# A change to a kernel

A Trainium2 kernel in Tile. Each change is traced through the code before it is run; then its result is given, and at the end why.

## The inputs

From the reference program:

~~~python
D_MODEL = 1024
BATCH = 1
SEQ = 512
DEPTH = 2
DEC_BATCH = 1
DEC_SEQ = 256
PAST_LEN = 128
GRID_W = 64
CHUNK = 128
SSD_HEADS = 8
SSD_HEADDIM = 64
SSD_WIDTH = SSD_HEADS * SSD_HEADDIM
SSD_GROUPS = 2
SSD_HPG = SSD_HEADS // SSD_GROUPS
SSD_STATE = 128
SSD_BC = SSD_GROUPS * SSD_STATE
SSD_XBC = SSD_WIDTH + 2 * SSD_BC
SSD_CONV = 5
RET_HEADS = 4
RET_QK = 64
RET_V = 128
RET_WIDTH = RET_HEADS * RET_V
ROPE_BASE = 10000.0
NA_HEADS = 8
NA_HEADDIM = 64
NA_WIDTH = NA_HEADS * NA_HEADDIM
NA_ROWS = 8
NA_COLS = 16
N_BRANCH = 3
BRANCH_WIDTH = 512
D_FF = 2816
FFN_CONV = 3
EPS = 1e-6
PROJ_SIZES = (SSD_WIDTH,
              SSD_XBC,
              2 * SSD_HEADS,
              RET_HEADS * RET_QK,
              RET_HEADS * RET_QK,
              RET_WIDTH,
              RET_WIDTH,
              NA_WIDTH,
              NA_WIDTH,
              NA_WIDTH,
              N_BRANCH * D_MODEL)
PROJ_TOTAL = sum(PROJ_SIZES)
~~~

The reference program's inputs, by name, type and shape:

~~~text
x_prompt: float32 [1, 512, 1024]
x_sample: float32 [1, 256, 1024]
norm_mix: float32 [2, 1024]
w_in: float32 [2, 1024, 7696]
gate_bias: float32 [2, 3072]
ssd_conv_w: float32 [2, 5, 1024]
ssd_conv_b: float32 [2, 1024]
ssd_dt_bias: float32 [2, 2, 8]
ssd_a_log: float32 [2, 2, 8]
ssd_d: float32 [2, 8]
ssd_norm: float32 [2, 512]
ret_theta: float32 [2, 2, 4]
na_rpb: float32 [2, 8, 15, 31]
w_branch: float32 [2, 3, 512, 1024]
w_out: float32 [2, 1024, 1024]
norm_ffn: float32 [2, 1024]
ffn_w_up: float32 [2, 1024, 5632]
ffn_conv_w: float32 [2, 3, 5632]
ffn_conv_b: float32 [2, 5632]
ffn_w_down: float32 [2, 2816, 1024]
norm_final: float32 [1024]
~~~

## The kernel

This version passes the check below. Parts that the changes do not touch are left out, as marked.

~~~python
import numpy as np
import concourse.bass as bass
import concourse.tile as tile
from concourse import mybir
F32 = mybir.dt.float32
F32R = mybir.dt.float32r
I32 = mybir.dt.int32
AF = mybir.ActivationFunctionType
OP = mybir.AluOpType
P = 128
D = 1024
NK = D // P
DEPTH = 2
TP = 512
TS = 256
T = TP + TS
NT = T // P
FF = 2816
NFF = FF // P
EPS = 1e-6
NEG = -1e30
ROWS_P = 8
GW = 64
XBC_TILES = (4, 5, 6, 7, 0, 1, 2, 3)
C_Z, C_XBC, C_DT, C_RQ, C_RV, C_RG = 0, 512, 1536, 1552, 2064, 2576
C_NQ, C_NK, C_NV, C_GATE = 3088, 3600, 4112, 4624
O_CW, O_CB, O_GB, O_DTB, O_AL, O_SD, O_TH, O_THP, O_FW, O_FB, O_SN = (
    0, 40, 48, 72, 88, 104, 112, 120, 124, 256, 300)
NPAR = 812
DOWN_GROUPS = tuple(tuple(range(a, b)) for a, b in zip((0, 3, 6, 9, 12, 15, 18), (3, 6, 9, 12, 15, 18, 22)))
TH = T // 2
def _ffn_order():
    ups = [f for g in DOWN_GROUPS for f in g]
    n = 0
    for g in DOWN_GROUPS:
        while n < min(g[-1] + 2, len(ups)):
            yield 0, ups[n]
            n += 1
        for f in g:
            yield 1, f
FFN_ORDER = tuple(_ffn_order())
def _fpiece(w, c0):
    return w[:, c0:c0 + P].reshape(NK, P, P).transpose(1, 0, 2).reshape(P, D)
def _pair(w, c0, c1):
    a, b = _fpiece(w, c0), _fpiece(w, c1)
    yield np.concatenate([a[:, :512], b[:, 512:]], 1)
    yield np.concatenate([b[:, :512], a[:, 512:]], 1)
def _tpieces(w, c0):
    for j in range(NK // 2):
        yield w[j * 2 * P:(j + 1) * 2 * P, c0:c0 + 512].reshape(2, P, 512).transpose(1, 0, 2).reshape(P, D)
def _na_bias(rpb):
    cols = np.arange(GW)
    start = np.clip(cols - 8, 0, GW - 16)
    L, H = rpb.shape[:2]
    padded = np.concatenate([rpb.reshape(L, H, -1), np.full((L, H, 1), NEG, rpb.dtype)], -1)
    none = padded.shape[-1] - 1
    out = np.full((6, P, 256), none, np.int64)
    for u in range(6):
        if u < 4:
            q = [(r, 16 * u + c) for r in range(8) for c in range(16)]
            blocks = [(0, 8), (8, 24), (24, 40), (40, 56), (56, 64)][u:u + 2]
            k = [(r, c) for a, b in blocks for r in range(8) for c in range(a, b)]
        else:
            q = [(r, c) for r in range(2 * (u - 4), 2 * (u - 4) + 2) for c in range(GW)]
            k = [(r, c) for r in range(4) for c in range(GW)]
        q, k = np.array(q), np.array(k)
        dr = k[None, :, 0] - q[:, None, 0] + 7
        dc = k[None, :, 1] - q[:, None, 1] + 15
        s = start[q[:, 1]][:, None]
        ok = (k[None, :, 1] >= s) & (k[None, :, 1] < s + 16)
        out[u, :, :len(k)] = np.where(ok, dr * 31 + np.clip(dc, 0, 30), none)
    b = padded[:, :, out]
    b = b.reshape(L, 4, 2, 6, P, 256).transpose(0, 3, 1, 4, 2, 5)
    return np.ascontiguousarray(b.reshape(L, 6, 4, P, 512))
def _params(i):
    L = DEPTH
    out = np.zeros((L, P, NPAR), np.float32)
    def feat(a, n):
        return a.reshape(n, P, -1).transpose(1, 0, 2).reshape(P, -1)
    for l in range(L):
        o = out[l]
        cw = i["ssd_conv_w"][l].T.reshape(8, P, 5)[list(XBC_TILES)]
        o[:, O_CW:O_CW + 40] = cw.transpose(1, 0, 2).reshape(P, 40)
        o[:, O_CB:O_CB + 8] = i["ssd_conv_b"][l].reshape(8, P)[list(XBC_TILES)].T
        o[:, O_GB:O_GB + 24] = feat(i["gate_bias"][l], 24)
        o[:, O_DTB:O_DTB + 16] = i["ssd_dt_bias"][l].reshape(1, 16)
        o[:, O_AL:O_AL + 16] = i["ssd_a_log"][l].reshape(1, 16)
        o[:, O_SD:O_SD + 8] = i["ssd_d"][l][None]
        o[:, O_TH:O_TH + 8] = i["ret_theta"][l].reshape(1, 8)
        th = i["ret_theta"][l]
        for s in range(2):
            o[s * 64:(s + 1) * 64, O_THP:O_THP + 4] = th[:, s::2].reshape(1, 4)
        o[:, O_FW:O_FW + 132] = feat(i["ffn_conv_w"][l].T, 44)
        o[:, O_FB:O_FB + 44] = feat(i["ffn_conv_b"][l], 44)
        o[:, O_SN:O_SN + 512] = i["ssd_norm"][l][None]
    return out
def layout(i):
    i = {k: np.asarray(v) for k, v in i.items()}
    wp, wz = [], []
    for l in range(DEPTH):
        w = i["w_in"][l]
        dz = np.concatenate([w[:, C_DT:C_DT + 16], w[:, C_Z:C_Z + 512]], 1)
        for s in range(2):
            for j in range(2):
                wz.append(dz[j * 512:(j + 1) * 512, s * 264:(s + 1) * 264]
                          .reshape(4, P, 264).transpose(1, 0, 2).reshape(P, 1056))
        for t in XBC_TILES:
            wp.append(_fpiece(w, C_XBC + t * P))
# ... lines 109 to 129 left out
    half = 32
    inv = np.float32(1.0) / (10000.0 ** (np.arange(half) / half)).astype(np.float32)
    ang = (np.arange(TP, dtype=np.float32)[:, None] * inv[None, :]).astype(np.float32)
    cs = np.stack([np.cos(ang), np.sin(ang)], 1).astype(np.float32)
    cs = cs.reshape(4, P, 64).transpose(1, 0, 2).reshape(P, 256)
# ... lines 135 to 143 left out
class Weights:
    SLOTS = 6
    def __init__(self, tc, pool, srcs, ahead_dma=3, ahead=2):
        self.nc, self.pool = tc.nc, pool
        self.srcs = srcs
        self.units = [(j, u) for j, s in enumerate(srcs) for u in range(4 if len(s) == 2 else 1)]
        self.raw, self.ready = {}, []
        self.nd = self.ns = self.ng = self.nf = 0
        self.ad, self.ahead = ahead_dma, ahead
        self.limit = len(self.units)
    def _dma(self):
        item = []
        for src, n in self.srcs[self.nd]:
            r = self.pool.tile([P, 1056], F32, name="wraw", tag="wraw", bufs=2)
            self.nc.sync.dma_start(r[:, :n], src)
            item.append(r[:, :n])
        self.raw[self.nd] = item
        self.nd += 1
    def _parts(self, r):
        n = r.shape[-1]
        hi = self.pool.tile([P, 1056], F32R, name="whi", tag="whi", bufs=self.SLOTS)
        lo = self.pool.tile([P, 1056], F32R, name="wlo", tag="wlo", bufs=self.SLOTS)
        self.nc.scalar.activation(hi[:, :n], r, AF.Copy)
        self.nc.vector.tensor_tensor(lo[:, :n], r, hi[:, :n].bitcast(F32), op=OP.subtract)
        self.ready.append((hi, lo))
        self.ns += 1
# ... lines 170 to 175 left out
        add = lambda o, x, y: self.nc.vector.tensor_tensor(o, x, y, op=OP.add)
# ... lines 177 to 192 left out
    def fill(self, ahead=None):
        n = min(self.limit, self.nf + self.SLOTS, self.ng + (ahead or self.ahead))
        while self.ns < n:
            self._split()
    def get(self, n=1):
        self.nf = self.ng
        self.ng += n
        while self.ns < self.ng:
            self._split()
        self.fill()
        return [self.ready.pop(0) for _ in range(n)]
    def free(self, n=1):
        self.nf += n
        self.fill(self.SLOTS)
class Side:
    def __init__(self):
        self.q = []
        self.acc = 0.0
    def add(self, gen):
        self.q.append(gen)
    def _one(self):
        while self.q:
            try:
                next(self.q[0])
                return True
            except StopIteration:
                self.q.pop(0)
        return False
    def pump(self, n):
        self.acc += n
        while self.acc >= 1.0:
            self.acc -= 1.0
            if not self._one():
                self.acc = 0.0
    def drain(self):
        while self._one():
            pass
def body(tc, nc, a, depth=DEPTH, dbg=None):
    from contextlib import ExitStack
    ctx = ExitStack()
    cst = ctx.enter_context(tc.tile_pool(name="cst", bufs=1))
    wpool = ctx.enter_context(tc.tile_pool(name="wts", bufs=1))
    base = ctx.enter_context(tc.tile_pool(name="base", bufs=1))
    dram = ctx.enter_context(tc.tile_pool(name="dram", bufs=1, space=bass.MemoryType.DRAM))
    psum = ctx.enter_context(tc.tile_pool(name="psum", bufs=8, space=bass.MemoryType.PSUM))
    mm = nc.tensor.matmul
    act, tt, stt, ts = (nc.scalar.activation, nc.vector.tensor_tensor,
                        nc.vector.scalar_tensor_tensor, nc.vector.tensor_scalar)
    BANKS = {"acc": 3, "mx": 2, "my": 2, "po": 1}
    turn = [0]
    def mxbank(name, tag=None):
        if tag is None:
            turn[0] ^= 1
            tag = ("mx", "my")[turn[0]]
        return psum.tile([P, 512], F32, name=name, tag=tag, bufs=BANKS[tag])
    jp = base.tile([P, 1024], I32, name="jp", tag="st4", bufs=2)[:, :P]
    nc.gpsimd.iota(jp, pattern=[[1, P]], base=0, channel_multiplier=-1)
    masks = {}
    for n, op in (("ident", OP.is_equal), ("U", OP.is_ge), ("Y", OP.is_le)):
        m = cst.tile([P, P], F32, name="mask" + n)
        ts(m, jp, 0.0, None, op0=op)
# ... lines 254 to 256 left out
    for n, op in (("V", OP.is_lt), ("W", OP.is_gt)):
        m = cst.tile([P, P], F32R, name="maskr" + n)
        ts(m, jp, 0.0, None, op0=op)
        maskr[n] = m
    mV, mW = (maskr[k].bitcast(F32) for k in ("V", "W"))
    ones = cst.tile([P, P], F32, name="ones")
    nc.vector.memset(ones, 1.0)
    coli = cst.tile([P, 1], I32, name="coli")
    nc.gpsimd.iota(coli, pattern=[[0, 1]], base=0, channel_multiplier=1)
    col = cst.tile([P, 2], F32, name="col")
    ts(col[:, 0:1], coli, -1.0, float(P - 1), op0=OP.mult, op1=OP.add)
    ts(col[:, 1:2], coli, 0.0, None, op0=OP.add)
    def tr(out, in_):
        nc.tensor.transpose(out, in_, ident)
    nhalf = cst.tile([P, 8], F32, name="nhalf")
    nc.vector.memset(nhalf, -0.5)
    rot = cst.tile([P, 4, 2, 32], F32, name="rot")
    hT = [cst.tile([P, NK, T], F32R, name="hTh"), cst.tile([P, NK, T], F32R, name="hTl")]
    E = [cst.tile([P, 3, 4, TH], F32R, name=n) for n in ("Eh", "El")]
    lo_, hi_ = slice(0, TH), slice(TH, T)
    R = {"11": [h[:, 0:4, lo_] for h in hT], "21": [h[:, 4:8, lo_] for h in hT],
# ... lines 278 to 290 left out
    W = Weights(tc, wpool, srcs)
    side = Side()
    def f_mm(acc, wh, wl, nk, r, parts=((0, TP), (TP, TS))):
        for c0, n in parts:
            for k in range(nk):
                o = acc[c0][:, :n]
                rh, rl = r[0][:, k, c0:c0 + n], r[1][:, k, c0:c0 + n]
                mm(o, wh[:, k, :], rh, start=(k == 0), stop=False)
                mm(o, wh[:, k, :], rl, start=False, stop=False)
                mm(o, wl[:, k, :], rh, start=False, stop=(k == nk - 1))
    def acc_tile():
        return {0: mxbank("acc", "acc"), TP: mxbank("acc", "acc")}
    RANGES = ((0, TP), (TP, TS))
    def f_job():
        (wh, wl), = W.get()
        v = lambda w: w[:, :D].rearrange("p (k c) -> p k c", c=P)
        acc = acc_tile()
        f_mm(acc, v(wh), v(wl), NK, hT)
        return acc
    def t_mm(o, t, ws, n, kper):
        ts_ = slice(t * P, (t + 1) * P)
        for k in range(NK):
            wh, wl = ws[k // kper]
            cs = slice((k % kper) * n, (k % kper) * n + n)
            mm(o, hT[0][:, k, ts_], wh[:, cs], start=(k == 0), stop=False)
            mm(o, hT[0][:, k, ts_], wl[:, cs], start=False, stop=False)
            mm(o, hT[1][:, k, ts_], wh[:, cs], start=False, stop=(k == NK - 1))
    def t_job(n, kper, evac, pump):
        ws = W.get(NK // kper)
        for t in range(NT):
            ps = mxbank("acc", "acc")
            t_mm(ps[:, :n], t, ws, n, kper)
            side.pump(pump)
            evac(t, ps)
    def split_to(dst, k0, k1, cols, ps, scale=None, eng=None):
        hi, lo = dst[0][:, k0:k1, cols], dst[1][:, k0:k1, cols]
        act(hi, ps, AF.Copy, scale=1.0 if scale is None else scale)
        if scale is None:
            tt(lo, ps, hi.bitcast(F32), op=OP.subtract)
        else:
            stt(lo, ps, scale, hi.bitcast(F32), op0=OP.mult, op1=OP.subtract)
    def st4(name):
        return base.tile([P, 1024], F32, name=name, tag="st4", bufs=2)
    def small(shape, name, bufs=4):
        return base.tile(shape, F32, name=name, tag="sm_" + name, bufs=bufs)
    def rstd_of(out, ssq, n, eps):
        w = out.shape[-1]
        nc.gpsimd.tensor_scalar(out, ssq, 1.0 / n, eps, op0=OP.mult, op1=OP.add)
        nc.gpsimd.tensor_tensor(out, out, nhalf[:, :w], op=OP.pow)
    def norm_rows(dst, x, gb):
        ssq = small([P, 1], "ssq")
        act(dst, x, AF.Square, accum_out=ssq)
        rs = small([P, 1], "rs")
        rstd_of(rs, ssq, D, EPS)
        stt(dst, x, rs, gb, op0=OP.mult, op1=OP.mult)
    f3 = lambda f: f[:, :512].rearrange("p (k c) -> p k c", c=P)
    def put(name, c, src):
        hi, lo = (r[:, :, c * P:(c + 1) * P] for r in R[name])
        act(hi, src, AF.Copy)
        tt(lo, src, hi.bitcast(F32), op=OP.subtract)
    kept = {}
    ORDER = (0, 3, 1, 4, 2, 5)
    def turned(xn, kind=None):
        for half in range(2):
            p3 = f3(mxbank("tp", kind))
            for k in range(4):
                tr(p3[:, k, :], xn[:, (half * 4 + k) * P:(half * 4 + k + 1) * P])
            yield p3
# ... lines 359 to 369 left out
        tt(t1, ps[0], f11, op=OP.subtract)
        put("t1", c, t1)
        put("22", c, ps[1])
        tt(t2, ps[1], t1, op=OP.subtract)
        return lambda: e_sums(c, f11, f21, t2)
    def e_sums(c, f11, f21, t2):
        put("t2", c, t2)
        tt(f21, f21, t2, op=OP.subtract)
        put("t4n", c, f21)
        tt(f11, f11, t2, op=OP.subtract)
        put("t3n", c, f11)
    def spill(t, xn, tile, f_scr, kind=None):
        for half, p3 in enumerate(turned(xn, kind)):
            put(("1", "2")[half] + ("1" if t < 3 else "2"), t % 3, p3)
            f = tile(half)
            act(f3(f), p3, AF.Copy)
            nc.sync.dma_start(f_scr[t, half], f[:, :512])
    def norm_then(step, t, x, gb, *args):
        xn = st4("xn")
        norm_rows(xn, x, gb)
        return lambda: step(t, xn, *args)
    def prod(bank, w, r, first):
        for k in range(4):
            o = bank[:, :TH]
            mm(o, w[0][:, k, :], r[0][:, k, :], start=first and k == 0, stop=False, skip_group_check=True)
            mm(o, w[0][:, k, :], r[1][:, k, :], start=False, stop=False, skip_group_check=True)
            mm(o, w[1][:, k, :], r[0][:, k, :], start=False, stop=k == 3, skip_group_check=True)
    def pair_products(v, g, tmp, done, vtag="acc", pump=0.0, first=None):
# ... lines 398 to 403 left out
        X = acc()
        prod(X, w["11"], R["11"], True)
        act(p1, X, AF.Copy)
        if first:
            first()
            Z = acc()
# ... lines 410 to 414 left out
            Y = acc()
# ... lines 416 to 418 left out
            V = acc(vtag)
# ... lines 420 to 430 left out
        Y = acc()
        prod(Y, w["s2"], R["t2"], True)
        tt(u, Y, p1, op=OP.subtract)
# ... lines 434 to 438 left out
        V = acc(vtag)
# ... lines 440 to 446 left out
        Z = acc()
# ... lines 448 to 452 left out
        def rest():
            prod(Z, w["s4n"], R["22"], False)
            stt(v[:, hi_], Z, -1.0, u, op0=OP.mult, op1=OP.subtract)
            W.free()
            side.pump(pump)
            done(0)
        late.append(rest)
    late = []
    def pending():
        while late:
            late.pop(0)()
    def load_gb(i):
        gb = base.tile([P, D], F32, name="gb", tag="gb", bufs=1)
        nc.sync.dma_start(gb, a["norms"][i])
        return gb
    x_scr = dram.tile([T, D], F32, name="x_scr")
    f_scrs = [dram.tile([NT, 2, P, 512], F32, name=f"f_scr{l}") for l in range(depth)]
    def bc(ap, shape):
        return ap.to_broadcast(shape)
    def layer(l, x_in, prev_x):
        last = l == depth - 1
        par = base.tile([P, NPAR], F32, name="par", tag="par", bufs=1)
# ... lines 475 to 478 left out
        m = mctx.enter_context(tc.tile_pool(name=f"mix{l}", bufs=1, reuse_waits="tile"))
        def mt(shape, name, tag, bufs, dt=F32):
            return m.tile(shape, dt, name=name, tag=tag, bufs=bufs)
        cwh = mt([P, 48], "cwh", "cwh", 1)
        ea = mt([P, 16], "ea", "ea", 1)
        gbh = base.tile([P, 24], F32, name="gbh", tag="gbh", bufs=1)
        def load_par():
            nc.sync.dma_start(par, a["par"][l])
            if l == 0:
                nc.sync.dma_start(rot.rearrange("p a b c -> p (a b c)"), a["rot"])
            ts(cwh, par[:, O_CW:O_CW + 48], 0.5, None, op0=OP.mult)
            ts(gbh, par[:, O_GB:O_GB + 24], 0.5, None, op0=OP.mult)
            act(ea, par[:, O_AL:O_AL + 16], AF.Exp)
        z_scr = dram.tile([T, 512], F32, name=f"z_scr{l}")
        xts = {}
        xbc_scr = dram.tile([8, P, T], F32, name=f"xbc_scr{l}")
        qk_scr = dram.tile([T, 512], F32, name=f"qk_scr{l}")
        rv_scr = dram.tile([T, 512], F32, name=f"rv_scr{l}")
        rg_scr = dram.tile([T, 512], F32, name=f"rg_scr{l}")
        nv_scr = dram.tile([T, 512], F32, name=f"nv_scr{l}")
        nq_scr = dram.tile([8, P, T], F32, name=f"nq_scr{l}")
        nk_scr = dram.tile([8, 192, T], F32, name=f"nk_scr{l}")
        gate_scr = dram.tile([24, P, T], F32, name=f"gate_scr{l}")
        t1_scr = dram.tile([3, P, 512], F32, name=f"t1_scr{l}")
        o_scr = [dram.tile([T, 512], F32, name=f"o_scr{l}_{b}") for b in range(3)]
        def silu2(dst, src):
            act(dst, src, AF.Tanh, scale=0.5)
            stt(dst, dst, 1.0, src, op0=OP.add, op1=OP.mult)
        def rows(scr, t):
            return scr[t * P:(t + 1) * P]
        dts = mt([P, NT, 16], "dts", "dts", 1)
        dtb = par[:, O_DTB:O_DTB + 16]
        def z_evac0(t, ps):
            tt(dts[:, t, :], ps[:, :16], dtb, op=OP.add)
            s = mt([P, 264], "zst", "cv", 6)
            silu2(s[:, :248], ps[:, 16:264])
            nc.sync.dma_start(rows(z_scr, t)[:, :248], s[:, :248])
        def z_evac1(t, ps):
            s = mt([P, 264], "zst", "cv", 6)
            silu2(s, ps[:, :264])
            nc.sync.dma_start(rows(z_scr, t)[:, 248:], s)
        def itile(i):
            return ip.tile([P, 512], F32, name="qt", tag="qt", bufs=6)
        if l == 0:
            gb = None
            ictx = ExitStack()
            ip = ictx.enter_context(tc.tile_pool(name="xin", bufs=1, reuse_waits="tile"))
            for t in ORDER[:2]:
                xts[t] = ip.tile([P, D], F32, name="xt", tag="xt", bufs=4)
# ... lines 528 to 531 left out
        for tp in range(NT // 2):
            pair = ORDER[2 * tp:2 * tp + 2]
            if l == 0:
                for t in pair:
                    if t not in xts:
                        xts[t] = ip.tile([P, D], F32, name="xt", tag="xt", bufs=4)
# ... lines 538 to 546 left out
        def rot_evac(t, ps):
# ... lines 548 to 560 left out
            nc.sync.dma_start(rows(qk_scr, t), out.rearrange("p h s c -> p (h s c)"))
        def copy_evac(scr):
            def f(t, ps):
                s = mt([P, 512], "cst", "cv", 6)
                act(s, ps, AF.Copy)
                nc.sync.dma_start(rows(scr, t), s)
            return f
        def silu_evac(scr):
            def f(t, ps):
                s = mt([P, 512], "cst", "cv", 6)
                silu2(s, ps)
                nc.sync.dma_start(rows(scr, t), s)
            return f
        def ssd():
            nctx = ExitStack()
            np_ = nctx.enter_context(tc.tile_pool(name=f"ssd{l}", bufs=1, reuse_waits="tile"))
            def nt(shape, name, tag, bufs, dt=F32):
                return np_.tile(shape, dt, name=name, tag=tag, bufs=bufs)
            N = NT * 16
# ... lines 580 to 597 left out
            lar = [np_.tile([P, NT, 16], F32R, name=n, tag=n, bufs=1) for n in ("lah", "lal")]
# ... lines 599 to 613 left out
            def load(c):
                xt = st4("xt8").rearrange("p (t c) -> p t c", c=P)
                nc.sync.dma_start(xt, xbc_scr[:, :, c * P:(c + 1) * P].rearrange("t p c -> p t c"))
                return xt
            def tokens(xt):
                ps = mxbank("xsT", "mx")
                for k in range(4):
                    tr(ps[:, k * P:(k + 1) * P], xt[:, 4 + k, :])
                xs = nt([P, 512], "xs", "tok", 2)
                act(xs, ps, AF.Copy)
                ps = mxbank("bT", "mx")
                for k in range(2):
                    tr(ps[:, k * P:(k + 1) * P], xt[:, k, :])
                b = nt([P, 256], "btok", "tb", 2)
                act(b, ps[:, :256], AF.Copy)
                return xs, b
# ... lines 630 to 644 left out
            pb = {3: None, 5: None}
            def back(cs):
                for c in cs:
                    xt = load(c)
                    xs, b = tokens(xt)
                    yield
                    pb[c - 1] = state(xs, b, 1, c, pb[c], "pb", 5)
                    yield
            for c in range(NT):
# ... lines 654 to 668 left out
                for g in range(2):
                    xp = mxbank("xp", "my")
                    for d, (mk, lm) in enumerate(((mU, "V"), (mY, "W"))):
                        for q in range(2):
                            ra = np_.tile([P, 4, P], F32R, name="ra", tag="rx", bufs=3)
# ... lines 674 to 721 left out
        PUMP_T = 2.7
# ... lines 723 to 741 left out
        def load_sums(c):
            f11, f21, f12, f22 = (mt([P, 512], "fq", "cv", 6) for _ in range(4))
            for f, (t, half) in ((f12, (c + 3, 0)), (f11, (c, 0)), (f22, (c + 3, 1)), (f21, (c, 1))):
                nc.sync.dma_start(f, f_scrs[l][t, half])
            tt(f12, f12, f11, op=OP.subtract)
            nc.sync.dma_start(t1_scr[c], f12)
            tt(f22, f22, f12, op=OP.subtract)
            e_sums(c, f3(f11), f3(f21), f3(f22))
# ... lines 750 to 759 left out
        def ret():
            nctx = ExitStack()
            np_ = nctx.enter_context(tc.tile_pool(name=f"ret{l}", bufs=1, reuse_waits="tile"))
            def nt(shape, name, tag, bufs, dt=F32):
                return np_.tile(shape, dt, name=name, tag=tag, bufs=bufs)
# ... lines 765 to 767 left out
            ii = np_.tile([P, 2, P], I32, name="ii", tag="e", bufs=2)
# ... lines 769 to 793 left out
            R = [nt([P, 4, P], "R", "pb", 6) for _ in range(NT)]
# ... lines 795 to 824 left out
            for c in range(NT):
# ... lines 826 to 844 left out
                act(kT.rearrange("p h c -> p (h c)"), ps[:64], AF.Copy, scale=0.125)
                yield
                sc = mxbank("rsc", "my")
                for h in range(4):
                    mm(sc[:, h * P:(h + 1) * P], kT[:, h, :], qT[:, h, :], start=True, stop=True)
                mt_ = nt([P, 4, P], "rm", "e", 2)
                tt(mt_, sc.rearrange("p (h c) -> p h c", c=P), dg, op=OP.mult)
                po = mxbank("rpo", "po")
                for h in range(4):
                    o = po[:, h * P:(h + 1) * P]
                    mm(o, mt_[:, h, :], v[:, h * P:(h + 1) * P], start=True, stop=False)
                    mm(o, qg[:, h, :], R[c][:, h, :], start=False, stop=True)
                yield
                y = nt([P, 4, P], "ry", "y", 2)
                yf = y.rearrange("p h c -> p (h c)")
                act(yf, po, AF.Copy)
                ssq = small([P, 4], "ssq4", 2)
                o = nt([P, 512], "ro", "o", 1)
                for h in range(4):
                    act(o[:, h * P:(h + 1) * P], y[:, h, :], AF.Square, accum_out=ssq[:, h:h + 1])
                rs = small([P, 4], "rs4", 2)
                rstd_of(rs, ssq, P / 4.0, 4.0 * EPS)
                tt(y, y, bc(rs[:, :, None], [P, 4, P]), op=OP.mult)
                tt(o, yf, rg, op=OP.mult)
                nc.sync.dma_start(o_scr[1][c * P:(c + 1) * P], o)
                yield
            nctx.close()
        VB = ((0, 8), (8, 24), (24, 40), (40, 56), (56, 64))
        def na():
            nctx = ExitStack()
            np_ = nctx.enter_context(tc.tile_pool(name=f"na{l}", bufs=1, reuse_waits="tile"))
            def nt(shape, name, tag, bufs, dt=F32):
                return np_.tile(shape, dt, name=name, tag=tag, bufs=bufs)
            vb = {}
            def v_block(j):
                if j not in vb:
                    v = nt([P, 512], "nv", "nv", 3)
                    if j < 5:
                        c0, c1 = VB[j]
                        src = nv_scr[:TP].rearrange("(r c) f -> r c f", c=GW)[:, c0:c1]
                        nc.sync.dma_start(v[:8 * (c1 - c0)], src)
                    else:
                        nc.sync.dma_start(v, nv_scr[TP + (j - 5) * P:TP + (j - 4) * P])
                    vb[j] = v
                return vb[j]
            for u in range(6):
                if u < 4:
                    k0 = 0 if u == 0 else 64 + (u - 1) * P
                    kt = [(v_block(u), 64 if u == 0 else P), (v_block(u + 1), 64 if u == 3 else P)]
                else:
                    k0 = TP
                    kt = [(v_block(5), P), (v_block(6), P)]
                nk = kt[0][1] + kt[1][1]
                po = mxbank("npo", "po")
                sums = small([P, 8], "sums", 2)
                for hp in range(4):
                    hs = slice(2 * hp, 2 * hp + 2)
                    q2 = nt([P, 2, P], "q2", "q2", 3, F32R)
                    kh = nt([P, 2, 256], "kh", "kh", 3, F32R)
                    kl = nt([64, 2, 256], "kl", "kl", 3, F32R)
                    nc.sync.dma_start(q2.bitcast(F32), nq_scr[hs, :, u * P:(u + 1) * P].rearrange("h p t -> p h t"))
                    nc.sync.dma_start(kh[:, :, :nk].bitcast(F32), nk_scr[hs, :P, k0:k0 + nk].rearrange("h p t -> p h t"))
                    nc.sync.dma_start(kl[:, :, :nk].bitcast(F32), nk_scr[hs, P:, k0:k0 + nk].rearrange("h p t -> p h t"))
                    bias = nt([P, 2, 256], "bias", "bias", 4)
                    nc.sync.dma_start(bias.rearrange("p s k -> p (s k)"), a["nab"][l, u, hp])
                    sc = mxbank("nsc", "my").rearrange("p (s k) -> p s k", s=2)
                    for s in range(2):
                        mm(sc[:, s, :nk], q2[:, s, :], kh[:, s, :nk], start=True, stop=False)
                        mm(sc[:, s, :nk], q2[:64, s, :], kl[:, s, :nk], start=False, stop=True)
                    sb = nt([P, 2, 256], "nsb", "rx", 3)
                    mx = small([P, 2], "nmx", 3)
                    for s in range(2):
                        nc.vector.tensor_tensor_reduce(
                            sb[:, s, :nk], sc[:, s, :nk], bias[:, s, :nk],
                            op0=OP.add, op1=OP.max, scale=1.0, scalar=NEG, accum_out=mx[:, s:s + 1])
                    ts(mx, mx, -1.0, None, op0=OP.mult)
                    for s in range(2):
                        act(sb[:, s, :nk], sb[:, s, :nk], AF.Exp, bias=mx[:, s:s + 1],
                            accum_out=sums[:, 2 * hp + s:2 * hp + s + 1])
                    yield
                    pt = mxbank("npt", "mx")
                    p3 = pt.rearrange("p (s j c) -> p s j c", s=2, c=P)
                    for s in range(2):
                        for j in range(2):
                            w = kt[j][1]
                            o = 0 if j == 0 else kt[0][1]
                            tr(p3[:w, s, j, :], sb[:, s, o:o + w])
                    pT = nt([P, 2, 2, P], "npT", "gm", 2)
                    if nk == 256:
                        act(pT.rearrange("p s j c -> p (s j c)"), pt, AF.Copy)
                    else:
                        for j in range(2):
                            w = kt[j][1]
                            act(pT[:w, :, j, :], p3[:w, :, j, :], AF.Copy)
                    for s in range(2):
                        h = 2 * hp + s
                        for j in range(2):
                            w = kt[j][1]
                            mm(po[:, h * 64:(h + 1) * 64], pT[:w, s, j, :], kt[j][0][:w, h * 64:(h + 1) * 64],
                               start=(j == 0), stop=(j == 1))
                    yield
                nc.vector.reciprocal(sums, sums)
                o = nt([P, 8, 64], "no", "o", 1)
                tt(o, po.rearrange("p (h c) -> p h c", c=64), bc(sums[:, :, None], [P, 8, 64]), op=OP.mult)
                of = o.rearrange("p h c -> p (h c)")
                if u < 4:
                    dst = o_scr[2][:TP].rearrange("(r b c) f -> b r c f", b=4, c=16)[u]
                else:
                    dst = o_scr[2][u * P:(u + 1) * P]
                nc.sync.dma_start(dst, of)
                yield
            nctx.close()
        PUMP = 1.2
        def pair(pool, tag, bufs, pump, evac):
            vg = [pool.tile([P, T], F32, name=n, tag=tag, bufs=bufs) for n in ("pv", "pg")]
            tmp = pool.tile([P, T], F32, name="pt", tag=tag, bufs=bufs)
            pair_products(*vg, tmp, lambda j: evac(j, vg[j]), pump=pump)
        def nq_evac(i, r):
            s = mt([P, T], "nst", "cv", 6)
            src = r[:, :TP].rearrange("p (r c) -> p r c", c=GW)
            if i < 4:
                act(s[:, :TP].rearrange("p (b r c) -> p r b c", b=4, c=16),
                    src.rearrange("p r (b c) -> p r b c", c=16), AF.Copy, scale=0.125)
                act(s[:, TP:T], r[:, TP:T], AF.Copy, scale=0.125)
            else:
                act(s[:, 0:64].rearrange("p (r c) -> p r c", c=8), src[:, :, 0:8], AF.Copy)
                act(s[:, 64:448].rearrange("p (b r c) -> p r b c", b=3, c=16),
                    src[:, :, 8:56].rearrange("p r (b c) -> p r b c", c=16), AF.Copy)
                act(s[:, 448:512].rearrange("p (r c) -> p r c", c=8), src[:, :, 56:64], AF.Copy)
                act(s[:, TP:T], r[:, TP:T], AF.Copy)
            hi, lo = (mt([P, T], n, "cv", 6, F32R) for n in ("nhi", "nlo"))
            act(hi, s, AF.Copy)
            tt(lo, s, hi.bitcast(F32), op=OP.subtract)
            for s_ in range(2):
                h, rw = 2 * (i % 4) + s_, slice(s_ * 64, s_ * 64 + 64)
                scr = nq_scr if i < 4 else nk_scr
                for j, part in enumerate((hi, lo) if i < 4 else (hi, hi, lo)):
                    nc.sync.dma_start(scr[h, j * 64:j * 64 + 64], part[rw].bitcast(F32))
        side.add(ret())
        for i in range(0, 8, 2):
            pair(m, "cv", 6, PUMP, lambda j, r, i=i: nq_evac(i + j, r))
        side.add(na())
        def gates(i, pool, tag, bufs, pump):
            def evac(j, g):
                act(g, g, AF.Tanh, bias=gbh[:, i + j:i + j + 1], scale=0.5)
                nc.sync.dma_start(gate_scr[i + j], g)
            pair(pool, tag, bufs, pump, evac)
# ... lines 992 to 998 left out
        bp = bctx.enter_context(tc.tile_pool(name=f"br{l}", bufs=1, reuse_waits="tile"))
        merged = bp.tile([P, 8, T], F32, name="merged")
        oT0 = [bp.tile([P, 4, T], F32R, name=n) for n in ("oT0h", "oT0l")]
        oT = [(oT0, 0), (hT, 0), (hT, 4)]
        def load_o(b):
            dst, k0 = oT[b]
            for t in range(NT):
                ot = bp.tile([P, 512], F32, name="ot", tag="ot", bufs=2)
                nc.sync.dma_start(ot, o_scr[b][t * P:(t + 1) * P])
                ps = mxbank("oT")
                p3 = ps.rearrange("p (k c) -> p k c", c=P)
                for k in range(4):
                    tr(p3[:, k, :], ot[:, k * P:(k + 1) * P])
                split_to(dst, k0, k0 + 4, slice(t * P, (t + 1) * P), p3)
                yield
        side.add(load_o(0))
        for i in range(NG1, 24, 2):
# ... lines 1016 to 1021 left out
        for b in range(3):
# ... lines 1023 to 1026 left out
            for mp in range(4):
                (wh, wl), = W.get()
                v = lambda w: w[:, :D].rearrange("p (m k c) -> p m k c", m=2, c=P)
                for mi in range(2):
                    mo = mp * 2 + mi
                    g = bp.tile([P, T], F32, name="g", tag="g", bufs=3)
# ... lines 1033 to 1047 left out
        fp = fctx.enter_context(tc.tile_pool(name=f"ffn{l}", bufs=1, side="right", reuse_waits="tile"))
        ap = fctx.enter_context(tc.tile_pool(name=f"act{l}", bufs=1, reuse_waits="tile"))
        x = fp.tile([P, NT, D], F32, name="x")
        def ftile(name, tag, bufs=1, dt=F32):
            return (ap if tag in ("ah", "al") else fp).tile([P, T], dt, name=name, tag=tag, bufs=bufs)
# ... lines 1053 to 1056 left out
        for half in range(2):
# ... lines 1058 to 1095 left out
        fin = {}
        def final(t, half):
            if t == half == 0:
                fin["gb"] = load_gb(2 * DEPTH)
# ... lines 1100 to 1114 left out
        for gi, g in enumerate(DOWN_GROUPS):
# ... lines 1116 to 1124 left out
            units = [(t, slice(half * 512, half * 512 + 512)) for t in ORDER for half in range(2)]
            def part(ps, u, js):
                tsl, cs = slice(u[0] * P, u[0] * P + P), u[1]
                for j in js:
                    (ah, al), (wh, wl) = acts[j], ws[j]
                    mm(ps, ah[:, tsl], wh[:, cs], start=(j == 0), stop=False)
                    mm(ps, ah[:, tsl], wl[:, cs], start=False, stop=False)
                    mm(ps, al[:, tsl], wh[:, cs], start=False, stop=(j == n - 1))
# ... lines 1133 to 1167 left out
def kernel(**inputs):
# ... lines 1169 to 1172 left out
    aps = {n: nc.dram_tensor(n, v.shape, mybir.dt.from_np(v.dtype), kind="ExternalInput").ap()
           for n, v in arrays.items()}
    outs = {"y_prompt": (1, TP, D), "y_sample": (1, TS, D)}
    for n, s in outs.items():
        aps[n] = nc.dram_tensor(n, s, F32, kind="ExternalOutput").ap()
# ... lines 1178 to 1182 left out
~~~

## The check

Each version is built for the chip and then run in the instruction-level simulator with its race detector on. The run must end, and the outputs must be finite and agree with the reference within bounds. A version can fail by a data race, a semaphore race, a deadlock, NaN or inf, wrong values, a read of memory that it has not written, or a refusal by the build. The simulator fills memory that was never written with NaN and refuses most reads of bytes that still belong to an earlier tile. Tile gives a tile its slot at its first write; tiles of one tag take their slots in the order in which the code first writes them, while other ready work may be reordered; a deadlock over slots is found when the kernel is built.

## Change 1, to the kernel above

~~~diff
--- before.py
+++ after.py
@@ -48,6 +48,7 @@
 def _tpieces(w, c0):
     for j in range(NK // 2):
         yield w[j * 2 * P:(j + 1) * 2 * P, c0:c0 + 512].reshape(2, P, 512).transpose(1, 0, 2).reshape(P, D)
+NAB = (0, 1, 1, 2, 3, 4)
 def _na_bias(rpb):
     cols = np.arange(GW)
     start = np.clip(cols - 8, 0, GW - 16)
@@ -69,9 +70,9 @@
         s = start[q[:, 1]][:, None]
         ok = (k[None, :, 1] >= s) & (k[None, :, 1] < s + 16)
         out[u, :, :len(k)] = np.where(ok, dr * 31 + np.clip(dc, 0, 30), none)
-    b = padded[:, :, out]
-    b = b.reshape(L, 4, 2, 6, P, 256).transpose(0, 3, 1, 4, 2, 5)
-    return np.ascontiguousarray(b.reshape(L, 6, 4, P, 512))
+    b = padded[:, :, out[[NAB.index(j) for j in range(5)]]]
+    b = b.reshape(L, 4, 2, 5, P, 256).transpose(0, 3, 1, 4, 2, 5)
+    return np.ascontiguousarray(b.reshape(L, 5, 4, P, 512))
 def _params(i):
     L = DEPTH
     out = np.zeros((L, P, NPAR), np.float32)
@@ -497,7 +498,8 @@
         rg_scr = dram.tile([T, 512], F32, name=f"rg_scr{l}")
         nv_scr = dram.tile([T, 512], F32, name=f"nv_scr{l}")
         nq_scr = dram.tile([8, P, T], F32, name=f"nq_scr{l}")
-        nk_scr = dram.tile([8, 192, T], F32, name=f"nk_scr{l}")
+        nk_scr = dram.tile([8, P, T], F32, name=f"nk_scr{l}")
+        nkl_scr = dram.tile([4, P, T], F32, name=f"nkl_scr{l}")
         gate_scr = dram.tile([24, P, T], F32, name=f"gate_scr{l}")
         t1_scr = dram.tile([3, P, 512], F32, name=f"t1_scr{l}")
         o_scr = [dram.tile([T, 512], F32, name=f"o_scr{l}_{b}") for b in range(3)]
@@ -875,84 +877,94 @@
             np_ = nctx.enter_context(tc.tile_pool(name=f"na{l}", bufs=1, reuse_waits="tile"))
             def nt(shape, name, tag, bufs, dt=F32):
                 return np_.tile(shape, dt, name=name, tag=tag, bufs=bufs)
-            vb = {}
-            def v_block(j):
-                if j not in vb:
-                    v = nt([P, 512], "nv", "nv", 3)
-                    if j < 5:
-                        c0, c1 = VB[j]
-                        src = nv_scr[:TP].rearrange("(r c) f -> r c f", c=GW)[:, c0:c1]
-                        nc.sync.dma_start(v[:8 * (c1 - c0)], src)
+            vs = {}
+            def values(hp, prompt):
+                cs, tag = slice(hp // 2 * 256, hp // 2 * 256 + 256), "nvp" if prompt else "nvs"
+                if hp % 2 == 0:
+                    v = vs[tag] = nt([P, 5 if prompt else 2, 256], "nv", tag, 1)
+                    if prompt:
+                        for j, (c0, c1) in enumerate(VB):
+                            src = nv_scr[:TP, cs].rearrange("(r c) f -> r c f", c=GW)[:, c0:c1]
+                            nc.sync.dma_start(v[:8 * (c1 - c0), j], src)
                     else:
-                        nc.sync.dma_start(v, nv_scr[TP + (j - 5) * P:TP + (j - 4) * P])
-                    vb[j] = v
-                return vb[j]
-            for u in range(6):
-                if u < 4:
-                    k0 = 0 if u == 0 else 64 + (u - 1) * P
-                    kt = [(v_block(u), 64 if u == 0 else P), (v_block(u + 1), 64 if u == 3 else P)]
-                else:
-                    k0 = TP
-                    kt = [(v_block(5), P), (v_block(6), P)]
-                nk = kt[0][1] + kt[1][1]
-                po = mxbank("npo", "po")
-                sums = small([P, 8], "sums", 2)
-                for hp in range(4):
-                    hs = slice(2 * hp, 2 * hp + 2)
-                    q2 = nt([P, 2, P], "q2", "q2", 3, F32R)
-                    kh = nt([P, 2, 256], "kh", "kh", 3, F32R)
-                    kl = nt([64, 2, 256], "kl", "kl", 3, F32R)
-                    nc.sync.dma_start(q2.bitcast(F32), nq_scr[hs, :, u * P:(u + 1) * P].rearrange("h p t -> p h t"))
-                    nc.sync.dma_start(kh[:, :, :nk].bitcast(F32), nk_scr[hs, :P, k0:k0 + nk].rearrange("h p t -> p h t"))
-                    nc.sync.dma_start(kl[:, :, :nk].bitcast(F32), nk_scr[hs, P:, k0:k0 + nk].rearrange("h p t -> p h t"))
-                    bias = nt([P, 2, 256], "bias", "bias", 4)
-                    nc.sync.dma_start(bias.rearrange("p s k -> p (s k)"), a["nab"][l, u, hp])
-                    sc = mxbank("nsc", "my").rearrange("p (s k) -> p s k", s=2)
-                    for s in range(2):
-                        mm(sc[:, s, :nk], q2[:, s, :], kh[:, s, :nk], start=True, stop=False)
-                        mm(sc[:, s, :nk], q2[:64, s, :], kl[:, s, :nk], start=False, stop=True)
-                    sb = nt([P, 2, 256], "nsb", "rx", 3)
-                    mx = small([P, 2], "nmx", 3)
-                    for s in range(2):
-                        nc.vector.tensor_tensor_reduce(
-                            sb[:, s, :nk], sc[:, s, :nk], bias[:, s, :nk],
-                            op0=OP.add, op1=OP.max, scale=1.0, scalar=NEG, accum_out=mx[:, s:s + 1])
-                    ts(mx, mx, -1.0, None, op0=OP.mult)
-                    for s in range(2):
-                        act(sb[:, s, :nk], sb[:, s, :nk], AF.Exp, bias=mx[:, s:s + 1],
-                            accum_out=sums[:, 2 * hp + s:2 * hp + s + 1])
+                        nc.sync.dma_start(v, nv_scr[TP:, cs].rearrange("(j p) f -> p j f", p=P))
+                return vs[tag]
+            for hp in range(4):
+                hs = slice(2 * hp, 2 * hp + 2)
+                for us in ((0, 1, 2, 3), (4, 5)):
+                    t0, tn = (0, TP) if us[0] == 0 else (TP, TS)
+                    q, kh = (nt([P, 2, tn], n, f"{n}{t0}", 1, F32R) for n in ("q2", "kh"))
+                    kl = nt([P, tn], "kl", f"kl{t0}", 1, F32R)
+                    for d_, s_ in ((q, nq_scr), (kh, nk_scr)):
+                        nc.sync.dma_start(d_.bitcast(F32), s_[hs, :, t0:t0 + tn].rearrange("h p t -> p h t"))
+                    nc.sync.dma_start(kl.bitcast(F32), nkl_scr[hp, :, t0:t0 + tn])
+                    v = values(hp, t0 == 0)
+                    po = mxbank("npo", "po")
+                    sums = small([P, 8], "sums", 2)
+                    for i, u in enumerate(us):
+                        if u < 4:
+                            k0 = 0 if u == 0 else 64 + (u - 1) * P
+                            kt = [(u, 64 if u == 0 else P), (u + 1, 64 if u == 3 else P)]
+                        else:
+                            k0 = 0
+                            kt = [(0, P), (1, P)]
+                        nk = kt[0][1] + kt[1][1]
+                        if u != 2:
+                            bias = nt([P, 2, 256], "bias", "bias", 3)
+                            nc.sync.dma_start(bias[:, :, :nk],
+                                              a["nab"][l, NAB[u], hp].rearrange("p (s k) -> p s k", s=2)[:, :, :nk])
+                        sc = mxbank("nsc", "my").rearrange("p (s k) -> p s k", s=2)
+                        for s in range(2):
+                            half = slice(64 * s, 64 * s + 64)
+                            qs, ks = slice(i * P, i * P + P), slice(k0, k0 + nk)
+                            mm(sc[:, s, :nk], q[:, s, qs], kh[:, s, ks], start=True, stop=False)
+                            mm(sc[:, s, :nk], q[half, s, qs], kl[half, ks], start=False, stop=True)
+                        sb = nt([P, 2, 256], "nsb", "rx", 3)
+                        mx = small([P, 2], "nmx", 3)
+                        for s in range(2):
+                            nc.vector.tensor_tensor_reduce(
+                                sb[:, s, :nk], sc[:, s, :nk], bias[:, s, :nk],
+                                op0=OP.add, op1=OP.max, scale=1.0, scalar=NEG, accum_out=mx[:, s:s + 1])
+                        ts(mx, mx, -1.0, None, op0=OP.mult)
+                        for s in range(2):
+                            act(sb[:, s, :nk], sb[:, s, :nk], AF.Exp, bias=mx[:, s:s + 1],
+                                accum_out=sums[:, 2 * i + s:2 * i + s + 1])
+                        yield
+                        pt = mxbank("npt", "mx")
+                        p3 = pt.rearrange("p (s j c) -> p s j c", s=2, c=P)
+                        for s in range(2):
+                            for j in range(2):
+                                w = kt[j][1]
+                                o = 0 if j == 0 else kt[0][1]
+                                tr(p3[:w, s, j, :], sb[:, s, o:o + w])
+                        pT = nt([P, 2, 2, P], "npT", "gm", 2)
+                        if nk == 256:
+                            act(pT.rearrange("p s j c -> p (s j c)"), pt, AF.Copy)
+                        else:
+                            for j in range(2):
+                                w = kt[j][1]
+                                act(pT[:w, :, j, :], p3[:w, :, j, :], AF.Copy)
+                        for s in range(2):
+                            h, c = 2 * (hp % 2) + s, (2 * i + s) * 64
+                            for j, (b, w) in enumerate(kt):
+                                mm(po[:, c:c + 64], pT[:w, s, j, :], v[:w, b, h * 64:(h + 1) * 64],
+                                   start=(j == 0), stop=(j == 1))
+                        yield
+                    n = 2 * len(us)
+                    nc.vector.reciprocal(sums[:, :n], sums[:, :n])
+                    o = nt([P, 8, 64], "no", "o", 1)
+                    tt(o[:, :n], po[:, :n * 64].rearrange("p (h c) -> p h c", c=64),
+                       bc(sums[:, :n, None], [P, n, 64]), op=OP.mult)
+                    of = o.rearrange("p h c -> p (h c)")
+                    hc = slice(hp * P, hp * P + P)
+                    if n == 8:
+                        dst = o_scr[2][:TP, hc].rearrange("(r b c) f -> b r c f", b=4, c=16)
+                        for u in us:
+                            nc.sync.dma_start(dst[u], of[:, u * P:u * P + P])
+                    else:
+                        nc.sync.dma_start(o_scr[2][TP:, hc].rearrange("(b p) f -> p b f", p=P),
+                                          of[:, :2 * P].rearrange("p (b f) -> p b f", f=P))
                     yield
-                    pt = mxbank("npt", "mx")
-                    p3 = pt.rearrange("p (s j c) -> p s j c", s=2, c=P)
-                    for s in range(2):
-                        for j in range(2):
-                            w = kt[j][1]
-                            o = 0 if j == 0 else kt[0][1]
-                            tr(p3[:w, s, j, :], sb[:, s, o:o + w])
-                    pT = nt([P, 2, 2, P], "npT", "gm", 2)
-                    if nk == 256:
-                        act(pT.rearrange("p s j c -> p (s j c)"), pt, AF.Copy)
-                    else:
-                        for j in range(2):
-                            w = kt[j][1]
-                            act(pT[:w, :, j, :], p3[:w, :, j, :], AF.Copy)
-                    for s in range(2):
-                        h = 2 * hp + s
-                        for j in range(2):
-                            w = kt[j][1]
-                            mm(po[:, h * 64:(h + 1) * 64], pT[:w, s, j, :], kt[j][0][:w, h * 64:(h + 1) * 64],
-                               start=(j == 0), stop=(j == 1))
-                    yield
-                nc.vector.reciprocal(sums, sums)
-                o = nt([P, 8, 64], "no", "o", 1)
-                tt(o, po.rearrange("p (h c) -> p h c", c=64), bc(sums[:, :, None], [P, 8, 64]), op=OP.mult)
-                of = o.rearrange("p h c -> p (h c)")
-                if u < 4:
-                    dst = o_scr[2][:TP].rearrange("(r b c) f -> b r c f", b=4, c=16)[u]
-                else:
-                    dst = o_scr[2][u * P:(u + 1) * P]
-                nc.sync.dma_start(dst, of)
-                yield
             nctx.close()
         PUMP = 1.2
         def pair(pool, tag, bufs, pump, evac):
@@ -977,9 +989,11 @@
             tt(lo, s, hi.bitcast(F32), op=OP.subtract)
             for s_ in range(2):
                 h, rw = 2 * (i % 4) + s_, slice(s_ * 64, s_ * 64 + 64)
-                scr = nq_scr if i < 4 else nk_scr
-                for j, part in enumerate((hi, lo) if i < 4 else (hi, hi, lo)):
+                scr, parts = (nq_scr, (lo, hi) if s_ else (hi, lo)) if i < 4 else (nk_scr, (hi, hi))
+                for j, part in enumerate(parts):
                     nc.sync.dma_start(scr[h, j * 64:j * 64 + 64], part[rw].bitcast(F32))
+            if i >= 4:
+                nc.sync.dma_start(nkl_scr[i - 4], lo.bitcast(F32))
         side.add(ret())
         for i in range(0, 8, 2):
             pair(m, "cv", 6, PUMP, lambda j, r, i=i: nq_evac(i + j, r))
~~~

### Trace

1. Hunks in order.
- `NAB` added; `_na_bias` keeps 5 of the 6 unit tables, shape (L,5,4,P,512).
- `nk_scr` shrinks to [8,128,T]; new `nkl_scr` [4,128,T].
- `na`: loops swapped to hp, then token group, then unit. New one-slot tags nvp, nvs, q20, q2512, kh0, kh512, kl0, kl512; "nv", "q2", "kh", "kl" go. "bias" drops to 3 slots, is loaded `:nk` wide, and is skipped at u=2. The second score matmul uses partitions `half`. `po` and `sums` are indexed by unit; output is stored per column block `hc`.
- `nq_evac`: q of odd heads is stored (lo, hi), k as (hi, hi), and the whole lo tile goes to `nkl_scr[i - 4]`.

2. Bias tables. `NAB.index(j)` for j=0..4 gives 0,1,3,4,5. `NAB[u]` then maps u=0→old 0, 1→old 1, 3→old 3, 4→old 4, 5→old 5. Do units 1 and 2 have the same table? Unit 1: query columns 16..31, key blocks (8,24),(24,40). Unit 2: queries 32..47, blocks (24,40),(40,56): both shifted by 16. `dc` and `dr` depend on differences only. `start = clip(cols - 8, 0, 48)` gives 8..23 and 24..39, unclipped in both, so `ok` agrees too. Both have nk=256. At u=2 the name `bias` still points at unit 1's tile of the same hp, which is allocated once more only at u=3; Tile releases it after its last reader. Reads `bias[:, s, :nk]` cover exactly what `bias[:, :, :nk]` loaded: 192 columns for u=0 and 3, 256 otherwise. The reuse is exact.

3. Split product. For i<4 and `s_`=0, `nq_scr[h]` rows 0:64 = hi, 64:128 = lo; for `s_`=1, rows 0:64 = lo, 64:128 = hi. `nk_scr[h]` is hi in both halves, j=0,1, inside 128 rows. The first matmul contracts 128 partitions: (q_hi+q_lo)·k_hi in either order. The second needs q_hi·k_lo. s=0: `q[0:64, 0]` is hi of head 2hp, `kl[0:64]` is `lo` rows 0:64, which is `rw` for `s_`=0, head `2 * (i % 4)` = 2hp with i-4 = hp. s=1: `q[64:128, 1]` is hi because of the swap, `kl[64:128]` is lo of head 2hp+1. All three terms are present.

4. Writers before readers. `nkl_scr[0..3]` are written for i=4..7 across all T columns. The last `done(0)` is deferred in `rest`, so is the evac for i=6 traced before `na` loads it? The calls to `pending` and the first pumps of `na` lie in lines left out. What the printed lines give: the old `na` read heads 4,5 (i=2 and 6) at hp=2 of u=0, after 4 yields; the new one reads them after 2×(9+5)=28 yields. Every scratch read moves later or stays, except token range: hp=0 now reads all tokens at once, and each evac writes all T columns. `nv_scr` reads: the old first step read prompt rows of all grid rows; sample rows move earlier, after 9 yields, and `t_job` writes the six tiles in one job.

5. Row tiles in one bank. The Trainium skill, TensorE: Matmul & The Clock Gate, says the tile row must match the start partition of both operands, at 0/32/64/96. For s=1 `q[half, ...]` and `kl[half, ...]` both start at 64, output at partition 0: legal. The PE sequence into bank `sc` is: full (s=0), rows 0:64 (s=0), full with start (s=1), rows 64:128 (s=1). The Trainium skill, PSUM — Partial Sum Buffer, warns that writes from different row tiles of one tiling mode into one bank and quadrant collide. Do the two 64-row matmuls overlap? They are not neighbours: `mm(sc[:, s, :nk], q[:, s, qs], kh[:, s, ks], start=True...)` for s=1 sits between, occupies all 128 rows, and matmuls start and end in program order. Its rows conflict with both half tiles, so the rows 64:128 matmul follows a full-array one exactly as the rows 0:64 one does. The next 64-row score matmul goes to another `sc` tile. How the detector treats a full tile followed by an upper half tile, the Trainium skill does not say; this stays the main risk. The s=1 start clears bits only after s=0's group has stopped.

6. Key and value indices. Prompt: k0 = 0, 64, 192, 320; ends 192, 320, 448, 512 ≤ 512, matching the layout 0:64, 64:448, 448:512 in `nq_evac`. Sample: tile starts at TP, k0=0, nk=256 = TS; qs = 0:128, 128:256. `v` block j holds 64,128,128,128,64 rows; `kt` reads block 0 with w=64 (u=0), block 4 with w=64 (u=3), never the unwritten partitions. Columns: hp=0,1 share cs 0:256 with h = 0..3; hp=2,3 share 256:512, giving global heads 4..7. Odd hp returns `vs[tag]` from the even hp.

7. `po`, `sums`, output. c = (2i+s)·64 runs 0..448 for the prompt, 0..192 for the sample; each two-matmul group finishes before the next start. n=8 or 4; reciprocal and `tt` touch only `[:n]`, all written. `of[:, u*P:u*P+P]` holds heads 2hp, 2hp+1, which are columns `hc`. Prompt: four DMAs to `dst[u]`, [8,16,128], disjoint; token r·64+16u+c matches query order (b r c). Sample: `(b p) f -> p b f`, [128,2,128] on both sides. Four hp cover all 512 columns.

8. Slots. Each new one-slot tag is refilled one hp later (v two later); its old readers are all traced earlier and need nothing traced later. The refill DMA for hp+1 prompt waits on hp's prompt matmuls, already ahead of the sample group in program order. "po" has one bank shared with `ret`, and `Side` runs `ret` to its end first. `po` is freed by the `tt` before the next allocation. No cycle forms.

9. SBUF per partition, changed tags. Old: nv 3×2048, q2 3×1024, kh 3×2048, kl 3×2048, bias 4×2048 = 6144+3072+6144+6144+8192 = 29696 B. New: nvp 5120, nvs 2048, q 4096+2048, kh 4096+2048, kl 2048+1024, bias 6144 = 28672 B. The pool shrinks by 1024 B. DMA dtypes match through `bitcast(F32)`, with contiguous last dims; SBUF sides slice dim 0 for partitions. Yields fall from 54 to... counted: old 6×9=54, new 4×14=56, two more; the drain lies in left-out lines.

10. Weighing. No certain fault appears in values, coverage, slots or space. The riskiest new access is `mm(sc[:, s, :nk], q[half, s, qs], kl[half, ks], ...)` at partition 64, a second row tile into the `sc` bank; the full-row start matmul of s=1 between the two half tiles closes it. A bank-conflict report there is possible, a build refusal less so. The forecast is a pass.

Verdict before the run: it passes the check (chance of passing: 77 in 100).

### Result

The version failed with a data race.

~~~text
PsumBankConflict: PSUM bank conflict (core 0): PE WRITE(nsc_3983) and the earlier PE WRITE(nsc_3983) both use PSUM bank 0, partitions 0-31, and nothing orders them: the earlier instruction is PE instruction #2055 and engine PE is only synchronized with PE instructions through #2018. PSUM collision: two Tensor Engine matmuls from different row tiles (stationary operands at SBUF partitions 0 and 64, tiling mode 64x128) write the same PSUM bank quadrant (partitions 0-127 and 0-127) without ordering. The PE array runs different row tiles of one tiling mode concurrently; on trn2 this is NRT error 1004 (PSUM_COLLISION) at 4 or more fp32 columns per matmul and silently wrong sums at 1-2 columns.
Prior Instruction I-3985 :  PE Matmult wait:S[DMAHW7_49]>=432 out=[dt.float32@nsc_3983_set:[[512, 128], [1, 192]]] in=[dt.float32r@kl_3969_set:[[512, 64], [1, 192]], dt.float32r@q2_3967_set:[[1024, 64], [1, 128]]] start_tensor_calc=False stop_tensor_calc=True tile_size=(64, 128) tile_position=(0, 0) 
Current Instruction I-3987 :  PE Matmult out=[dt.float32@nsc_3983_set+256:[[512, 128], [1, 192]]] in=[dt.float32r@kl_3969_set+32768:[[512, 64], [1, 192]], dt.float32r@q2_3967_set+66048:[[1024, 64], [1, 128]]] start_tensor_calc=False stop_tensor_calc=True tile_size=(64, 128) tile_position=(64, 0) 
~~~

## Trying a fix

The message names two PE writes to one tile, `nsc_3983`, in bank 0. I-3985 is the second matmul of s=0, on `q[half, s, qs]` and `kl[half, ks]` at partition 0, tile_position (0, 0). I-3987 is the same line for s=1, at partition 64. The race detector does not take the full-array `start=True` matmul between them as ordering the row tiles of mode 64x128, so step 5 dismissed the risk wrongly. PE is synchronized only through #2018, before #2055. The change's `half` slice set it off; the old `q2[:64]` and `kl` stayed at row 0. A repair must supply a semaphore-backed order. Reducing s=0 before the s=1 matmuls supplies it through the DVE, without the SBUF that a `kl` held on 64 partitions needs. Other printed short contractions start at partition 0.

~~~diff
--- before.py
+++ after.py
@@ -915,4 +915,6 @@
                                               a["nab"][l, NAB[u], hp].rearrange("p (s k) -> p s k", s=2)[:, :, :nk])
                         sc = mxbank("nsc", "my").rearrange("p (s k) -> p s k", s=2)
+                        sb = nt([P, 2, 256], "nsb", "rx", 3)
+                        mx = small([P, 2], "nmx", 3)
                         for s in range(2):
                             half = slice(64 * s, 64 * s + 64)
@@ -920,7 +922,4 @@
                             mm(sc[:, s, :nk], q[:, s, qs], kh[:, s, ks], start=True, stop=False)
                             mm(sc[:, s, :nk], q[half, s, qs], kl[half, ks], start=False, stop=True)
-                        sb = nt([P, 2, 256], "nsb", "rx", 3)
-                        mx = small([P, 2], "nmx", 3)
-                        for s in range(2):
                             nc.vector.tensor_tensor_reduce(
                                 sb[:, s, :nk], sc[:, s, :nk], bias[:, s, :nk],
~~~

The s=0 reduce waits for the matmul at row 0, and Tile's same-bank ordering makes the s=1 matmuls wait for that reduce, so the row 64 write is ordered. A later tile in the bank waits for the s=1 reduce through the slot's release. Values, slot counts and space are unchanged. The risk is that disjoint columns get no bank dependency, or that a hidden fault follows; both look small. Chance of passing: 86 in 100.

The patched version passed the check.

The run confirms that reducing s=0 before the s=1 matmuls orders the two row tiles and that no second fault shows; it was not run on a chip. The patch cures the fault with a real wait and keeps the whole change. It holds both matmuls of s=1, the full-array one included, until the reduce of s=0 is done. It gives up no overlap of the two, because in change 1 both reduces already waited for all four matmuls into the bank. "A repair must supply a semaphore-backed order" is too strict: separate banks for the two heads, or one row tile for both as before the change, would also remove the fault. "Other printed short contractions start at partition 0" guesses at `qT` in `ret`, whose allocation is left out.

## Why change 1 failed

The deciding rule is in the Trainium skill, PSUM — Partial Sum Buffer: different row tiles of one tiling mode must not write one bank and quadrant at the same time, and software has to synchronize them. Before the change, `q2[:64, s, :]` and `kl[:, s, :nk]` kept both heads in row tile 0. That page measures error 1004 on trn2; whether the 128-row matmul prevents the overlap on a chip was not run.

The trace in hindsight. Step 5 found the right pair and rule, then closed it wrongly: "They are not neighbours" and "Its rows conflict with both half tiles" do not synchronize the two writes for the race detector; step 10 repeated "the full-row start matmul of s=1 between the two half tiles closes it". It left as the main risk "a full tile followed by an upper half tile", whereas the message names the two half tiles. In the printed loop of the change both `half` slices write one `mxbank("nsc", "my")` tile with no other engine's access between them, so nothing forces a wait. The patched version puts the reduce of s=0 there.

Step 4's "hp=0 now reads all tokens at once" is too broad: the first loads take the 512 prompt tokens, and the sample tokens follow after 9 yields. Its "Every scratch read moves later or stays" also misses that hp=1 and hp=2 read some tokens earlier than before: hp=1 reads those of u=3 after 14 yields, not 29. The failure does not turn on either. The counts of 4, 28, 54 and 56 yields and of 29696 and 28672 B recount correctly.

To carry over. To the race detector, a full-array matmul issued between two row tiles of one tiling mode is not synchronization.
